# A change to a kernel

A Trainium2 kernel in Tile for eight cores. Each change is traced through the code before it is run; then its result is given, and at the end why.

## The inputs

From the reference program:

~~~python
D_MODEL = 1024
BATCH = 1
SEQ = 1024
DEPTH = 2
HEAD_DIM = 64
N_DIFF_HEADS = 6
DIFF_QK_DIM = HEAD_DIM // 2
N_GQA_HEADS = 6
N_GQA_KV_HEADS = 2
GQA_GROUP = N_GQA_HEADS // N_GQA_KV_HEADS
N_MEM_HEADS = 4
N_MEM = 256
GRID_W = 64
Q_BLOCK = 128
ROPE_THETA = 10000.0
NORM_EPS = 1e-6
DIFF_W = N_DIFF_HEADS * HEAD_DIM
GQA_W = N_GQA_HEADS * HEAD_DIM
GQA_KV_W = N_GQA_KV_HEADS * HEAD_DIM
MEM_W = N_MEM_HEADS * HEAD_DIM
D_MIX = DIFF_W + GQA_W + MEM_W
IN_SIZES = [DIFF_W, DIFF_W, DIFF_W, DIFF_W, GQA_W, GQA_KV_W, GQA_KV_W, GQA_W, MEM_W, MEM_W]
D_IN = sum(IN_SIZES)
IN_OFFSETS = [int(v) for v in np.cumsum(IN_SIZES)[:-1]]
kernel_name = "hybrid_diffattn_axialgqa_memxattn_encoder"
_drawn_inputs = setup_float32
def setup_float32(seed: int = 0) -> dict:
    key = jax.random.key(0)
    ks = jax.random.split(key, 14)
    f32 = jnp.float32
    n = jax.random.normal
    return {
        "x": n(ks[0], (BATCH, SEQ, D_MODEL), f32),
        "mem": n(ks[1], (BATCH, N_MEM, D_MODEL), f32),
        "pre_norm": 1.0 + 0.02 * n(ks[2], (DEPTH, D_MODEL), f32),
        "w_in": n(ks[3], (DEPTH, D_MODEL, D_IN), f32) * D_MODEL ** -0.5,
        "diff_lambda": 0.1 * n(ks[4], (DEPTH, 4, DIFF_QK_DIM), f32),
        "diff_subln": 1.0 + 0.02 * n(ks[5], (DEPTH, HEAD_DIM), f32),
        "gqa_q_norm": 1.0 + 0.02 * n(ks[6], (DEPTH, HEAD_DIM), f32),
        "gqa_k_norm": 1.0 + 0.02 * n(ks[7], (DEPTH, HEAD_DIM), f32),
        "mem_norm": 1.0 + 0.02 * n(ks[8], (DEPTH, D_MODEL), f32),
        "w_mem_kv": n(ks[9], (DEPTH, D_MODEL, 2 * MEM_W), f32) * D_MODEL ** -0.5,
        "w_out": n(ks[10], (DEPTH, D_MIX, D_MODEL), f32) * D_MIX ** -0.5,
        "post_norm": 1.0 + 0.02 * n(ks[11], (DEPTH, D_MODEL), f32),
    }
def setup_float32(seed=0):
    import zlib
    import numpy as np
    out = dict(_drawn_inputs(seed))
    spreads = {}
    factors = {'gqa_q_norm': 8.0,
     'gqa_k_norm': 8.0,
     'mem_norm': 8.0,
     'diff_lambda': 4.883,
     'diff_subln': 8.0}
    for name, (base, spread) in spreads.items():
        noise = np.random.default_rng([zlib.crc32(name.encode()), seed]).standard_normal(out[name].shape)
        drawn = base * np.exp(spread * noise) if base else spread * noise
        out[name] = __import__('jax').numpy.asarray(drawn.astype(out[name].dtype))
    for name, factor in factors.items():
        out[name] = (out[name] * factor).astype(out[name].dtype)
    return out
def setup_inputs():
    return {k: jnp.asarray(v).astype(jnp.bfloat16) for k, v in setup_float32(0).items()}
~~~

## The kernel

This version passes the check below. Parts that the changes do not touch are left out, as marked.

~~~python
import math
from contextlib import ExitStack
import numpy as np
import concourse.bass as bass
from concourse import mybir
F32 = mybir.dt.float32
BF = mybir.dt.bfloat16
FP16 = mybir.dt.float16
AF = mybir.ActivationFunctionType
ALU = mybir.AluOpType
AX = mybir.AxisListType
GROUPS = [list(range(8))]
EPS = 1e-6
DW = 384 + 390
GW = 256 + 130
MW = 260
BIG, TINY = 1e30, 1e-20
# ... lines 18 to 24 left out
def _tables():
    t = np.arange(1024)
    inv = 10000.0 ** (-np.arange(0, 32, 2, dtype=np.float64) / 32)
    def cs(pos):
        a = pos[:, None] * inv[None, :]
        return np.cos(a), np.sin(a)
    lc, ls = cs(t)
    rc, rs = cs(t // 64)
    cc, s_c = cs(t % 64)
# ... lines 34 to 36 left out
def kernel(tc, ins, outs):
    nc = tc.nc
    out = outs[0]
    V, S, P, T = nc.vector, nc.scalar, nc.gpsimd, nc.tensor
    def bc(ap, axis, n):
        a = ap.unsqueeze(axis)
        shape = list(a.shape)
        shape[axis] = n
        return a.to_broadcast(shape)
    table = nc.inline_tensor(_tables(), name="rope_table")
    eyes = nc.inline_tensor(np.eye(128, dtype=np.float16), name="eye_table")
    with ExitStack() as es:
        cp = es.enter_context(tc.sbuf_pool(name="consts", bufs=1))
        wp = es.enter_context(tc.sbuf_pool(name="weights", bufs=1))
        sb = es.enter_context(tc.sbuf_pool(name="work", bufs=2))
        pp = es.enter_context(tc.psum_pool(name="psum", bufs=1))
        ET = mybir.EngineType
        es.enter_context(tc.manual_schedule(engines={ET.PE, ET.Activation, ET.DVE, ET.SP}))
        def ps_s(dt=F32):
            return pp.tile([128, 512 if dt == F32 else 1024], dt, tag="s", bufs=3, name="ps_s")
        def ps_st():
            return pp.tile([128, 2, 512], F32, tag="st", bufs=2, name="ps_st")
        def ps_pv():
            return pp.tile([128, 512], F32, tag="pv", bufs=1, name="ps_pv")
        x0 = cp.tile([128, 1024], BF, name="x0")
# ... lines 62 to 64 left out
        gpre_r = cp.tile([16, 128], BF, name="gpre_r")
# ... lines 66 to 68 left out
        P.dma_start(out=rope[:], in_=table[bass.ds(pid * 128, 128), :])
# ... lines 70 to 80 left out
        def load_w(l, nm):
            lo, hi = cols[nm]
            t = wp.tile([128, 8, hi - lo], BF, tag="w" + nm, name="w" + nm)
            nc.sync.dma_start(out=t[:], in_=srcs[l][:, :, lo:hi])
            ws[l][nm] = t
        def load_wout(l):
            t = wp.tile([128, 8, 1024], BF, tag="wout", name="wout")
            nc.sync.dma_start(out=t[:], in_=ins["w_out"][l, :, :].rearrange("(k p) c -> p k c", p=128))
            wout.append(t)
        ws = [{}, {}]
        wout = []
        for nm in ("dk", "dv", "dq"):
            load_w(0, nm)
        gmem_r = cp.tile([8, 128], BF, name="gmem_r")
        nc.scalar.dma_start(out=gmem_r[:], in_=ins["mem_norm"][0, :].rearrange("(k p) -> k p", p=128))
        gkn = cp.tile([128, 2, 64], BF, name="gkn")
        nc.scalar.dma_start(out=gkn[:], in_=ins["gqa_k_norm"][:, :].partition_broadcast(128))
        gqn = cp.tile([128, 2, 64], BF, name="gqn")
        nc.scalar.dma_start(out=gqn[:], in_=ins["gqa_q_norm"][:, :].partition_broadcast(128))
        sln = cp.tile([128, 2, 64], BF, name="sln")
        nc.scalar.dma_start(out=sln[:], in_=ins["diff_subln"][:, :].partition_broadcast(128))
        dlm = cp.tile([128, 2, 4, 32], BF, name="dlm")
        nc.scalar.dma_start(out=dlm[:], in_=ins["diff_lambda"][:, :, :].partition_broadcast(128))
        load_w(0, "g")
        memt = cp.tile([128, 2, 1024], BF, name="memt")
        nc.sync.dma_start(out=memt[:], in_=ins["mem"][0, :, :].rearrange("(t p) d -> p t d", p=128))
        wmem = cp.tile([128, 8, 128], BF, name="wmem")
        gpost = cp.tile([128, 2, 1024], BF, name="gpost")
# ... lines 109 to 116 left out
        P.memset(mhalf[:], -0.5)
        pd_ = cp.tile([128, DW], FP16, name="pd_")
        pg_ = cp.tile([128, GW], FP16, name="pg_")
        P.memset(pd_[:, 384:], 1.0)
        qbd = cp.tile([128, 3, 4, 128], FP16, name="qbd")
        V.memset(qbd[:], 0.0)
        identb = cp.tile([128, 128], BF, name="identb")
        V.tensor_copy(identb[:], ident[:])
        def rsqrt(ss, n, scale, tag):
            a = sb.tile([128, n], F32, tag=tag + "a", name=tag + "a")
            P.tensor_scalar(a[:], ss, scale, EPS, ALU.mult, ALU.add)
            r = sb.tile([128, n], F32, tag=tag + "r", name=tag + "r")
            P.tensor_tensor(r[:], a[:], mhalf[:, :n], ALU.pow)
            return r
        gT = cp.tile([128, 16], F32, name="gT")
        pt = ps_s(BF)
        T.transpose(pt[:, :16], gpre_r[:], identb[:16, :16])
# ... lines 134 to 139 left out
        ones16 = cp.tile([128, 128], FP16, name="ones16")
        ones32 = cp.tile([1, 128], F32, name="ones32")
        qg = cp.tile([128, 6, 128], FP16, name="qg")
# ... lines 143 to 145 left out
        subg = cp.tile([128, 2, 64], F32, name="subg")
        neglam = cp.tile([128, 2], F32, name="neglam")
        def axial_tables(g, l, scale, nm):
# ... lines 149 to 151 left out
            P.tensor_scalar(gf[:], g[:, l, :], scale, 0.0, ALU.mult, ALU.add)
            P.tensor_tensor(c[:], acos, gf[:], ALU.mult)
# ... lines 154 to 156 left out
            P.tensor_tensor(s4[:, :, 0, :], a4[:, :, 0, :], g4[:, :, 1, :], ALU.mult)
            P.tensor_tensor(s4[:, :, 1, :], a4[:, :, 1, :], g4[:, :, 0, :], ALU.mult)
            return c, s
        big = cp.tile([128, 8 * (DW + GW)], FP16, name="big")
        dall = big[:, 0 : 8 * DW].rearrange("p (r f) -> p r f", r=8)
        gall = big[:, 8 * DW :].rearrange("p (r f) -> p r f", r=8)
        mall = cp.tile([128, 8, MW], FP16, name="mall")
        junk = cp.tile([128, 1024], FP16, name="junk")
        fin = cp.tile([128, 4, 8, 256], BF, name="fin")
        class Exchange:
# ... lines 167 to 173 left out
            def send(self, i, src):
                self.incs[i] = self.c.remote_dma_broadcast_einops(
                    self.dsts[i], src, remote_sem=self.c.sems[i], repeat="R p f -> S p R f"
                )
            def wait(self, i):
                self.c.wait_inc(self.c.sems[i], self.incs[i], acquire=[self.dsts[i]])
            def close(self):
                self.stack.close()
        def proj(hT, w):
            p = ps_s()
            n = w.shape[2]
            for k in range(8):
                T.matmul(p[:, 0:n], lhsT=hT[:, k, :], rhs=w[:, k, :], start=(k == 0), stop=(k == 7))
            return p
        def rope_lin(xs, nb, o):
            x4 = xs.rearrange("p (b t d) -> p b t d", b=nb, t=2)
            t1 = sb.tile([128, nb, 32], FP16, tag="r1", name="r1")
            t2 = sb.tile([128, nb, 2, 16], FP16, tag="r2", name="r2")
            V.tensor_tensor(t1[:], xs.rearrange("p (b d) -> p b d", b=nb), bc(lcos[:], 1, nb), ALU.mult)
            V.tensor_tensor(t2[:, :, 0, :], x4[:, :, 1, :], bc(lsin[:, 0:16], 1, nb), ALU.mult)
            V.tensor_tensor(t2[:, :, 1, :], x4[:, :, 0, :], bc(lsin[:, 16:32], 1, nb), ALU.mult)
            V.tensor_tensor(o, t1[:].rearrange("p b d -> p (b d)"), t2[:].rearrange("p b t d -> p (b t d)"), ALU.add)
        def rope_axial_a(xs, nh, tab, tag):
# ... lines 197 to 199 left out
            V.tensor_tensor(sq[:], x3, x3, ALU.mult)
            ss = sb.tile([128, nh], F32, tag="hss", name="hss")
            V.tensor_reduce(ss[:], sq[:], AX.X, ALU.add)
            r = rsqrt(ss[:], nh, 1.0 / 64, "h" + tag)
            t1 = sb.tile([128, nh, 64], FP16, tag="r1", name="r1")
            t2 = sb.tile([128, nh, 2, 2, 16], FP16, tag="r2", name="r2")
            x5 = xs.rearrange("p (h b t d) -> p h b t d", h=nh, b=2, t=2)
            s4 = s[:].rearrange("p (b t d) -> p b t d", b=2, t=2)
            V.tensor_tensor(t1[:], x3, bc(c[:], 1, nh), ALU.mult)
            for t in range(2):
                V.tensor_tensor(t2[:, :, :, t, :], x5[:, :, :, 1 - t, :], bc(s4[:, :, t, :], 1, nh), ALU.mult)
            t3 = sb.tile([128, nh, 64], FP16, tag="r3", name="r3")
            V.tensor_tensor(t3[:], t1[:], t2[:].rearrange("p h b t d -> p h (b t d)"), ALU.add)
            return t3, r
        def rope_axial_b(tr, o):
            V.tensor_tensor(o, tr[0][:], bc(tr[1][:], 2, 64), ALU.mult)
        def flip(src, cuts, dt=FP16):
            p = ps_s(dt)
            for i, (lo, hi) in enumerate(cuts):
                T.transpose(p[0 : hi - lo, i * 128 : (i + 1) * 128], src[:, lo:hi], ident[:])
            return p
# ... lines 221 to 225 left out
        def mem_norms():
            ss = cp.tile([128, 2], F32, name="mss")
            for t in range(2):
                S.activation(junk[:], memt[:, t, :], AF.Square, accum_out=ss[:, t : t + 1])
            r = rsqrt(ss[:], 2, 1.0 / 1024, "mr")
            pt = ps_s(BF)
            T.transpose(pt[:, :8], gmem_r[:], identb[:8, :8])
            V.tensor_copy(gM[:], pt[:, :8])
            for t in range(2):
                V.tensor_scalar(mn[:, t, :], memt[:, t, :], r[:, t : t + 1], None, ALU.mult)
        def mem_flip(t, half):
            p = flip(mn[:, t, half * 512 : half * 512 + 512], G128)
            V.tensor_tensor(
                hm[:, t, half * 4 : half * 4 + 4, :],
                p[:, 0:512].rearrange("p (k t) -> p k t", k=4),
                bc(gM[:, 4 * half : 4 + 4 * half], 2, 128),
                ALU.mult,
            )
        def mem_proj():
            p = ps_s()
            for t in range(2):
                for k in range(8):
                    T.matmul(
# ... lines 249 to 254 left out
            S.copy(
# ... lines 256 to 258 left out
            P.tensor_scalar(pm[:], vm[:], rope[:, 193:194], 0.0, ALU.mult, ALU.add)
            pk = ps_s()
            for k in range(8):
                T.matmul(pk[:, 0:256], lhsT=wmem[:, k, :], rhs=hm[:, :, k, :], start=(k == 0), stop=(k == 7))
            V.scalar_tensor_tensor(pm[:, 0:256], pk[:, 0:256], rope[:, 192:193], pm[:, 0:256], ALU.mult, ALU.add)
            A.x.send(2, pm[:])
        class Layer:
            pass
        def begin(L, l, xt, idt, dt):
# ... lines 268 to 270 left out
            S.activation(junk[:], xt[:], AF.Square, accum_out=ss[:])
            L.hT = sb.tile([128, 8, 128], FP16, tag="hT", bufs=1, name="hT")
            for half in range(2):
                p = ps_s(dt)
                for j in range(4):
                    k = half * 4 + j
                    T.transpose(p[:, j * 128 : (j + 1) * 128], xt[:, k * 128 : (k + 1) * 128], idt[:])
                V.tensor_tensor(
                    L.hT[:, half * 4 : half * 4 + 4, :],
                    p[:, 0:512].rearrange("p (k t) -> p k t", k=4),
                    bc(gT[:, 8 * l + 4 * half : 8 * l + 4 * half + 4], 2, 128),
                    ALU.mult,
                )
# ... lines 284 to 290 stand in the diff
            L.od = sb.tile([128, 12, 65], F32, tag="od", bufs=1, name="od")
        def diff_kv_1(L):
            p = proj(L.hT, L.w["dk"])
            xdk = sb.tile([128, 384], FP16, tag="xdk", name="xdk")
            S.activation(xdk[:], p[:, 0:384], AF.Copy, scale=L.rstd[:])
            L.kd = sb.tile([128, 384], FP16, tag="kd", name="kd")
            rope_lin(xdk[:], 12, L.kd[:])
        def diff_kv_2(L):
            p = proj(L.hT, L.w["dv"])
            S.activation(
                pd_[:, 384:].rearrange("p (h d) -> p h d", h=6)[:, :, 0:64],
                p[:, 0:384].rearrange("p (h d) -> p h d", h=6),
# ... lines 303 to 305 left out
        def diff_kv_3(L):
            p = flip(L.kd, G128[:3])
            V.tensor_copy(pd_[:, 0:384], p[:, 0:384])
            L.x.send(0, pd_[:])
        def diff_q_1(L):
            p = proj(L.hT, L.w["dq"])
            xdq = sb.tile([128, 384], FP16, tag="xdk", name="xdq")
            S.activation(xdq[:], p[:, 0:384], AF.Copy, scale=L.rstd[:])
            L.qd = sb.tile([128, 384], FP16, tag="kd", name="qd")
            rope_lin(xdq[:], 12, L.qd[:])
        def diff_q_2(L):
            p = flip(L.qd, G128[:3])
            for j in range(4):
                (V.tensor_copy if j % 2 else S.copy)(
                    qbd[32 * j : 32 * j + 32, :, j, :],
                    p[32 * j : 32 * j + 32, 0:384].rearrange("p (g q) -> p g q", g=3),
                )
        def gqa_kv_1(L):
            p = proj(L.hT, L.w["g"])
            xk = sb.tile([128, 128], FP16, tag="xk", name="xk")
            S.activation(xk[:], p[:, 0:128], AF.Copy, scale=L.rstd[:])
            S.activation(
# ... lines 328 to 336 left out
        def gqa_kv_3(L):
            p = flip(L.kg, G64[:2])
            V.tensor_copy(pg_[0:64, 0:256], p[0:64, 0:256])
            L.x.send(1, pg_[:])
        def gqa_q_1(L):
            p = proj(L.hT, L.w["gq"])
            xgq = sb.tile([128, 384], FP16, tag="xgq", name="xgq")
            S.activation(xgq[:], p[:, 0:384], AF.Copy, scale=L.rstd[:])
            L.gq = sb.tile([128, 384], FP16, tag="gq", name="gq")
            L.qr = rope_axial_a(xgq[:], 6, tabs[L.l][0], "q")
        def gqa_q_2(L):
            rope_axial_b(L.qr, L.gq[:].rearrange("p (h d) -> p h d", h=6))
# ... lines 349 to 358 stand in the diff
            S.activation(L.xmq[:], p[:, 0:256], AF.Copy, scale=L.rstd[:])
            gating(L, p[:, 256:512], 768, 1024)
        def mem_q_2(L):
            p = flip(L.xmq, G128[:2])
            for j in range(2):
                V.tensor_copy(
                    qm[64 * j : 64 * j + 64, :, j, :],
                    p[64 * j : 64 * j + 64, 0:256].rearrange("p (h q) -> p h q", h=2),
# ... lines 367 to 375 stand in the diff
        def values(po, pe, kt2, n, v):
            for u in range(2):
                kt = 2 * kt2 + u
                for j in range(n):
                    T.matmul(
                        po[:, j * 65 : (j + 1) * 65],
                        lhsT=pe[:, u, j * 128 : (j + 1) * 128],
                        rhs=v(kt, j),
                        start=(kt == 0 and j == 0),
                        stop=(kt == 7 and j == n - 1),
                        skip_group_check=True,
                    )
        def diff_values(g):
            return lambda kt, j: dall[:, kt, 384 + (2 * g + j // 2) * 65 : 384 + (2 * g + j // 2) * 65 + 65]
        def diff_attention(L, groups, filler):
            steps = [(g, kt2) for g in groups for kt2 in range(4)]
            pes, pos = {}, {}
            def scores(g, kt2):
                st = ps_st()
                for u in range(2):
                    T.matmul(
                        st[:, u, :],
                        lhsT=dall[:, 2 * kt2 + u, g * 128 : (g + 1) * 128],
                        rhs=qbd[:, g, :, :],
                        start=True,
                        stop=True,
                    )
                pe = sb.tile([128, 2, 512], BF, tag="pe", bufs=4, name="pe")
                S.activation(pe[:], st[:], AF.Exp, scale=32.0**-0.5)
                pes[g, kt2] = pe
            scores(*steps[0])
            for i, (g, kt2) in enumerate(steps):
                if i + 1 < len(steps):
                    scores(*steps[i + 1])
                if filler:
                    filler.pop(0)()
                if kt2 == 0:
                    pos[g] = ps_pv()
                values(pos[g], pes[g, kt2], kt2, 4, diff_values(g))
                if kt2 == 3:
# ... lines 416 to 422 stand in the diff
            rl = sb.tile([128, 6], F32, tag="rl", bufs=1, name="rl")
# ... lines 424 to 466 stand in the diff
                        V.tensor_reduce(mx[:, j, hf : hf + 1], p[:], AX.X, ALU.max)
                nmf = sb.tile([128, 4], F32, tag="nmf", bufs=1, name="nmf")
                V.tensor_reduce(nmf[:], mx[:], AX.X, ALU.max, negate=True)
                p = ps_s()
                for j in range(4):
                    T.matmul(
                        p[0:1, j * 128 : (j + 1) * 128], lhsT=nmf[:, j : j + 1], rhs=ident32[:], start=True, stop=True
# ... lines 474 to 480 stand in the diff
                        T.matmul(
                            st[:, u, :], lhsT=ones32[:], rhs=nrf[:], start=True, stop=False, skip_group_check=True
# ... lines 483 to 499 stand in the diff
                p = ps_s()
                for j in range(2):
                    T.matmul(
                        p[:, j * 256 : (j + 1) * 256],
                        lhsT=qm[:, hp, j, :],
                        rhs=mall[:, 4 * L.l + hp, 0:256],
                        start=True,
                        stop=True,
                    )
                V.tensor_reduce(
                    L.nmm[:, 2 * hp : 2 * hp + 2], p[:].rearrange("p (h m) -> p h m", h=2), AX.X, ALU.max, negate=True
                )
        def mem_row(L):
            p = ps_s()
            for h in range(4):
                T.matmul(
                    p[0:1, h * 128 : (h + 1) * 128], lhsT=L.nmm[:, h : h + 1], rhs=ident[:], start=True, stop=True
                )
            L.nrow = sb.tile([1, 512], FP16, tag="nrow", name="nrow")
            S.copy(L.nrow[:], p[0:1, :])
        def mem_scores(L):
            st = ps_st()
            for t in range(2):
                T.matmul(st[:, t, :], lhsT=ones16[0:1, :], rhs=L.nrow[:], start=True, stop=False, skip_group_check=True)
                for hp in range(2):
                    T.matmul(
                        st[:, t, hp * 256 : (hp + 1) * 256],
                        lhsT=mall[:, 4 * L.l + hp, t * 128 : (t + 1) * 128],
                        rhs=qm[:, hp, :, :],
                        start=False,
                        stop=True,
                        skip_group_check=True,
                    )
            L.pem = sb.tile([128, 2, 512], FP16, tag="pem", bufs=1, name="pem")
            S.activation(L.pem[:], st[:], AF.Exp, scale=0.125)
        def mem_values(L):
            po = ps_s()
            for h in range(4):
                for t in range(2):
                    c0 = t * 130 + (h % 2) * 65
                    T.matmul(
                        po[:, h * 65 : (h + 1) * 65],
                        lhsT=L.pem[:, t, h * 128 : (h + 1) * 128],
                        rhs=mall[:, 4 * L.l + 2 + h // 2, c0 : c0 + 65],
                        start=(t == 0),
                        stop=(t == 1),
                    )
            o4 = po[:, 0:260].rearrange("p (h d) -> p h d", h=4)
            rc = sb.tile([128, 4], F32, tag="rc", name="rc")
            V.reciprocal(rc[:], o4[:, :, 64])
            on = sb.tile([128, 4, 64], FP16, tag="on", name="on")
            V.tensor_tensor(on[:], o4[:, :, 0:64], bc(rc[:], 2, 64), ALU.mult)
            P.tensor_tensor(
                L.mixed[:, 768:1024], on[:].rearrange("p h d -> p (h d)"), L.gate[:, 768:1024], ALU.mult
            )
        def gqa_max_steps(L):
            L.mx = [sb.tile([128, 3, 2], F32, tag=f"mx{kv}", name=f"mx{kv}") for kv in range(2)]
            L.nm = [sb.tile([128, 3], FP16, tag=f"nm{kv}", name=f"nm{kv}") for kv in range(2)]
            def step(kv, j, hf):
                def f():
# ... lines 560 to 567 stand in the diff
                    V.tensor_reduce(L.mx[kv][:, j, hf : hf + 1], p[:], AX.X, ALU.max)
                    if j == 2 and hf == 1:
                        V.tensor_reduce(L.nm[kv][:], L.mx[kv][:], AX.X, ALU.max, negate=True)
                return f
            return [step(kv, j, hf) for kv in range(2) for j in range(3) for hf in range(2)]
        def gqa_row(L, kv):
            p = ps_s()
            for j in range(3):
                T.matmul(
                    p[64:65, j * 128 : (j + 1) * 128], lhsT=L.nm[kv][:, j : j + 1], rhs=ident[:], start=True, stop=True
                )
            S.copy(qg[64:65, 3 * kv : 3 * kv + 3, :], p[64:65, 0:384].rearrange("p (n q) -> p n q", n=3))
        def gqa_attention(L, filler):
            steps = [(kv, kt2) for kv in range(2) for kt2 in range(4)]
            pes, pos = {}, {}
            def scores(kv, kt2):
                st = ps_st()
                for u in range(2):
                    T.matmul(
                        st[:, u, 0:384],
                        lhsT=gall[:, 2 * kt2 + u, kv * 128 : (kv + 1) * 128],
                        rhs=qg[:, 3 * kv : 3 * kv + 3, :],
                        start=True,
                        stop=True,
                    )
                pe = sb.tile([128, 2, 384], FP16, tag="pe", bufs=4, name="pe")
                S.activation(pe[:], st[:, :, 0:384], AF.Exp)
                pes[kv, kt2] = pe
            scores(*steps[0])
            for i, (kv, kt2) in enumerate(steps):
                if i + 1 < len(steps):
                    scores(*steps[i + 1])
                if filler:
                    filler.pop(0)()
                if kt2 == 0:
                    pos[kv] = ps_pv()
                values(
                    pos[kv], pes[kv, kt2], kt2, 3, lambda kt, j: gall[:, kt, 256 + kv * 65 : 256 + kv * 65 + 65]
                )
                if kt2 == 3:
                    o3 = pos[kv][:, 0:195].rearrange("p (h d) -> p h d", h=3)
                    rg = sb.tile([128, 3], F32, tag="rg", name="rg")
                    V.reciprocal(rg[:], o3[:, :, 64])
                    for j in range(3):
                        c0 = 384 + (3 * kv + j) * 64
                        V.scalar_tensor_tensor(
                            L.mixed[:, c0 : c0 + 64],
                            o3[:, j, 0:64],
                            rg[:, j : j + 1],
                            L.gate[:, c0 : c0 + 64],
                            ALU.mult,
                            ALU.mult,
                        )
        def fallback(L):
            _, (bad,) = nc.values_load_multi_w_load_instructions(
                L.badi[0:1, 0:1], engines=[ET.PE, ET.Activation, ET.DVE, ET.Pool, ET.SP], min_val=0, max_val=256
# ... lines 624 to 663 stand in the diff
            xn = sb.tile([128, 1024], FP16 if l == 0 else BF, tag=f"xn{l}", bufs=1, name=f"xn{l}")
            npc = 2 if l == 0 else 4
            wd = 1024 // npc
            for q in range(npc):
                cs = slice(q * wd, (q + 1) * wd)
                V.scalar_tensor_tensor(xn[:, cs], yg[:, cs], ry[:], L.xt[:, cs], ALU.mult, ALU.add)
            L.xn = xn
        A = Layer()
        A.x = Exchange([dall, gall, mall[:]])
        begin(A, 0, x0, identb, BF)
        V.tensor_copy(lcos[:], rope[:, 0:32])
        V.tensor_copy(lsin[:], rope[:, 32:64])
        P.memset(pg_[:], 1.0)
        P.memset(vm[:], 1.0)
        tabs = [[None, axial_tables(gkn, 0, 1.0, "k")], [None, None]]
        diff_kv_1(A)
        diff_kv_2(A)
        diff_kv_3(A)
        hold_loads(pd_[0:1, 0:2])
        nc.sync.dma_start(out=wmem[:], in_=ins["w_mem_kv"][0, :, :].rearrange("(k p) c -> p k c", p=128))
        diff_q_1(A)
        gqa_kv_1(A)
        diff_q_2(A)
        gqa_kv_2(A)
        gqa_kv_3(A)
# ... lines 689 to 698 left out
        nc.sync.dma_start(out=gpost[:], in_=ins["post_norm"][:, :].partition_broadcast(128))
        V.memset(ones16[:], 1.0)
        mem_norms()
        V.memset(qg[:], 0.0)
        V.memset(qm[:], 0.0)
        tabs[0][0] = axial_tables(gqn, 0, 0.125, "q")
        P.memset(ones32[:], 1.0)
        P.tensor_copy(ident32[:], ident[:])
        lprod = cp.tile([128, 2, 2, 32], F32, name="lprod")
        P.tensor_tensor(lprod[:], dlm[:, :, 0::2, :], dlm[:, :, 1::2, :], ALU.mult)
        lsum = cp.tile([128, 4], F32, name="lsum")
        lexp = cp.tile([128, 4], F32, name="lexp")
        def lambdas():
            V.tensor_reduce(lsum[:], lprod[:].rearrange("p a b c -> p (a b) c"), AX.X, ALU.add)
            S.activation(lexp[:], lsum[:], AF.Exp)
            for l in range(2):
                li = 0.8 - 0.6 * math.exp(-0.3 * l)
                P.tensor_scalar(subg[:, l, :], sln[:, l, :], 1.0 - li, 0.0, ALU.mult, ALU.add)
                P.tensor_tensor(
                    neglam[:, l : l + 1], lexp[:, 2 * l + 1 : 2 * l + 2], lexp[:, 2 * l : 2 * l + 1], ALU.subtract
                )
                P.tensor_scalar(neglam[:, l : l + 1], neglam[:, l : l + 1], -li, 0.0, ALU.add, ALU.add)
        mem_flip(0, 0)
# ... lines 722 to 727 stand in the diff
            [
                lambda: mem_flip(1, 0),
                lambda: mem_flip(1, 1),
                lambda: mem_proj(),
                lambda: lambdas(),
                lambda: gqa_q_1(A),
# ... lines 734 to 800 stand in the diff
            B.x.send(2 + q, xt[:, q * 256 : (q + 1) * 256])
        for q in range(4):
            B.x.wait(2 + q)
        B.x.close()
        for q in range(4):
            nc.sync.dma_start(out=ov[:, :, q * 256 : (q + 1) * 256], in_=fin[:, q, :, :])
~~~

## The check

Each version is built for the chip and then run in the instruction-level simulator with its race detector on. The run must end, and the outputs must be finite and agree with the reference within bounds. A version can fail by a data race, a semaphore race, a deadlock, NaN or inf, wrong values, a read of memory that it has not written, or a refusal by the build. The simulator fills memory that was never written with NaN and refuses most reads of bytes that still belong to an earlier tile. Tile gives a tile its slot at its first write; tiles of one tag take their slots in the order in which the code first writes them, while other ready work may be reordered; a deadlock over slots is found when the kernel is built.

## Change 1, to the kernel above

~~~diff
--- before.py
+++ after.py
@@ -284,7 +284,7 @@
             L.rstd = rsqrt(ss[:], 1, 1.0 / 1024, "rx")
             L.half_r = sb.tile([128, 1], F32, tag="half_r", name="half_r")
             P.tensor_scalar(L.half_r[:], L.rstd[:], 0.5, 0.0, ALU.mult, ALU.add)
-            L.raw = sb.tile([128, 1024], FP16, tag="raw", bufs=1, name="raw")
+            L.raw = sb.tile([128, 1024], F32, tag="raw", bufs=1, name="raw")
             L.th = sb.tile([128, 1024], FP16, tag="th", bufs=1, name="th")
             L.gate = sb.tile([128, 1024], FP16, tag="gate", bufs=1, name="gate")
             L.mixed = sb.tile([128, 1024], FP16, tag="mixed", bufs=1, name="mixed")
@@ -349,10 +349,19 @@
         def gqa_q_3(L):
             p = flip(L.gq, G64)
             V.tensor_copy(qg[0:64, :, :], p[0:64, 0:768].rearrange("p (h q) -> p h q", h=6))
-        def gating(L, p, lo, hi):
+        def gating(L, p, lo, hi, g=None):
             S.activation(L.th[:, lo:hi], p, AF.Tanh, scale=L.half_r[:])
-            V.tensor_scalar(L.raw[:, lo:hi], p, L.half_r[:], None, ALU.mult)
-            V.scalar_tensor_tensor(L.gate[:, lo:hi], L.th[:, lo:hi], 1.0, L.raw[:, lo:hi], ALU.add, ALU.mult)
+            V.scalar_tensor_tensor(L.raw[:, lo:hi], L.th[:, lo:hi], 1.0, p, ALU.add, ALU.mult)
+            if g is None:
+                P.tensor_scalar(L.gate[:, lo:hi], L.raw[:, lo:hi], L.half_r[:], 0.0, ALU.mult, ALU.add)
+            else:
+                P.tensor_scalar(L.raw[:, lo:hi], L.raw[:, lo:hi], L.half_r[:], 0.0, ALU.mult, ALU.add)
+                P.tensor_tensor(
+                    L.gate[:, lo:hi].rearrange("p (h d) -> p h d", h=6),
+                    L.raw[:, lo:hi].rearrange("p (h d) -> p h d", h=6),
+                    g,
+                    ALU.mult,
+                )
         def mem_q_1(L):
             p = proj(L.hT, L.w["m"])
             L.xmq = sb.tile([128, 256], FP16, tag="xmq", name="xmq")
@@ -367,9 +376,7 @@
                 )
         def diff_gate(L):
             p = proj(L.hT, L.w["dg"])
-            gating(L, p[:, 0:384], 0, 384)
-            g6 = L.gate[:, 0:384].rearrange("p (h d) -> p h d", h=6)
-            P.tensor_tensor(g6, g6, bc(subg[:, L.l, :], 1, 6), ALU.mult)
+            gating(L, p[:, 0:384], 0, 384, bc(subg[:, L.l, :], 1, 6))
         def gqa_gate(L):
             p = proj(L.hT, L.w["gg"])
             gating(L, p[:, 0:384], 384, 768)
@@ -416,7 +423,7 @@
                     V.tensor_copy(
                         L.od[:, 4 * g : 4 * g + 4, :], pos[g][:, 0:260].rearrange("p (j d) -> p j d", j=4)
                     )
-        def diff_finish(L):
+        def diff_finish_1(L):
             rd = sb.tile([128, 12], F32, tag="rd", bufs=1, name="rd")
             V.reciprocal(rd[:], L.od[:, :, 64])
             L.rd = rd
@@ -424,43 +431,47 @@
             r2 = rd[:].rearrange("p (h t) -> p h t", t=2)
             V.tensor_scalar(rl[:], r2[:, :, 1], neglam[:, L.l : L.l + 1], None, ALU.mult)
             o5 = L.od[:].rearrange("p (h t) d -> p h t d", t=2)
-            d1 = sb.tile([128, 6, 64], F32, tag="d1", bufs=1, name="d1")
+            L.d1 = sb.tile([128, 6, 64], F32, tag="d1", bufs=1, name="d1")
             d2 = sb.tile([128, 6, 64], F32, tag="d2", bufs=1, name="d2")
-            V.tensor_tensor(d1[:], o5[:, :, 0, 0:64], bc(r2[:, :, 0], 2, 64), ALU.mult)
             P.tensor_tensor(d2[:], o5[:, :, 1, 0:64], bc(rl[:], 2, 64), ALU.mult)
-            V.tensor_tensor(d1[:], d1[:], d2[:], ALU.add)
-            V.tensor_tensor(d2[:], d1[:], d1[:], ALU.mult)
+            V.tensor_tensor(L.d1[:], o5[:, :, 0, 0:64], bc(r2[:, :, 0], 2, 64), ALU.mult)
+            L.d2 = d2
+        def diff_finish_2(L):
+            V.tensor_tensor(L.d1[:], L.d1[:], L.d2[:], ALU.add)
+            V.tensor_tensor(L.d2[:], L.d1[:], L.d1[:], ALU.mult)
             ssd = sb.tile([128, 6], F32, tag="ssd", bufs=1, name="ssd")
-            V.tensor_reduce(ssd[:], d2[:], AX.X, ALU.add)
-            rr = rsqrt(ssd[:], 6, 1.0 / 64, "d")
+            V.tensor_reduce(ssd[:], L.d2[:], AX.X, ALU.add)
+            L.rr = rsqrt(ssd[:], 6, 1.0 / 64, "d")
             g6 = L.gate[:, 0:384].rearrange("p (h d) -> p h d", h=6)
-            V.tensor_tensor(d1[:], d1[:], g6, ALU.mult)
+            V.tensor_tensor(L.d1[:], L.d1[:], g6, ALU.mult)
+        def diff_finish_3(L):
             V.tensor_tensor(
-                L.mixed[:, 0:384].rearrange("p (h d) -> p h d", h=6), d1[:], bc(rr[:], 2, 64), ALU.mult
+                L.mixed[:, 0:384].rearrange("p (h d) -> p h d", h=6), L.d1[:], bc(L.rr[:], 2, 64), ALU.mult
             )
-        def diff_check(L):
+        def diff_check_1(L):
             ext = sb.tile([128, 2], F32, tag="ext", name="ext")
             V.tensor_reduce(ext[:, 0:1], L.od[:, :, 64], AX.X, ALU.max)
             V.tensor_reduce(ext[:, 1:2], L.rd[:], AX.X, ALU.max)
-            bad16 = sb.tile([128, 2], FP16, tag="bad16", name="bad16")
-            V.tensor_scalar(bad16[:, 0:1], ext[:, 0:1], BIG, None, ALU.is_gt)
-            V.tensor_scalar(bad16[:, 1:2], ext[:, 1:2], 1.0 / TINY, None, ALU.is_gt)
+            L.bad16 = sb.tile([128, 2], FP16, tag="bad16", name="bad16")
+            V.tensor_scalar(L.bad16[:, 0:1], ext[:, 0:1], BIG, None, ALU.is_gt)
+            V.tensor_scalar(L.bad16[:, 1:2], ext[:, 1:2], 1.0 / TINY, None, ALU.is_gt)
+        def diff_check_2(L):
             p = ps_s()
-            T.matmul(p[0:1, 0:2], lhsT=ones16[:, 0:1], rhs=bad16[:], start=True, stop=True)
+            T.matmul(p[0:1, 0:2], lhsT=ones16[:, 0:1], rhs=L.bad16[:], start=True, stop=True)
             badf = sb.tile([1, 1], F32, tag="badf", name="badf")
             V.tensor_reduce(badf[:], p[0:1, 0:2], AX.X, ALU.add)
             L.badi = sb.tile([1, 1], mybir.dt.int32, tag="badi", name="badi")
             V.tensor_copy(L.badi[:], badf[:])
         def diff_exact(L):
-            for g in range(3):
+            with tc.For_i(0, 3, 1) as g:
                 mx = sb.tile([128, 4, 2], F32, tag="mxf", bufs=1, name="mxf")
                 for j in range(4):
                     for hf in range(2):
                         p = ps_s()
                         T.matmul(
                             p[:],
-                            lhsT=qbd[:, g, j, :],
-                            rhs=dall[:, 4 * hf : 4 * hf + 4, g * 128 : (g + 1) * 128],
+                            lhsT=qbd[:, bass.ds(g, 1), j, :].rearrange("p a q -> p (a q)"),
+                            rhs=dall[:, 4 * hf : 4 * hf + 4, bass.ds(g * 128, 128)],
                             start=True,
                             stop=True,
                         )
@@ -474,7 +485,7 @@
                     )
                 nrf = sb.tile([1, 512], F32, tag="nrf", bufs=1, name="nrf")
                 S.copy(nrf[:], p[0:1, :])
-                po = ps_pv()
+                po = ps_s()
                 for kt2 in range(4):
                     st = ps_st()
                     for u in range(2):
@@ -483,17 +494,23 @@
                         )
                         T.matmul(
                             st[:, u, :],
-                            lhsT=dall[:, 2 * kt2 + u, g * 128 : (g + 1) * 128],
-                            rhs=qbd[:, g, :, :],
+                            lhsT=dall[:, 2 * kt2 + u, bass.ds(g * 128, 128)],
+                            rhs=qbd[:, bass.ds(g, 1), :, :],
                             start=False,
                             stop=True,
                             skip_group_check=True,
                         )
-                    pe = sb.tile([128, 2, 512], BF, tag="pe", bufs=4, name="pe")
+                    pe = sb.tile([128, 2, 512], BF, tag="pef", bufs=1, name="pef")
                     S.activation(pe[:], st[:], AF.Exp, scale=32.0**-0.5)
-                    values(po, pe, kt2, 4, diff_values(g))
-                V.tensor_copy(L.od[:, 4 * g : 4 * g + 4, :], po[:, 0:260].rearrange("p (j d) -> p j d", j=4))
-            diff_finish(L)
+                    values(
+                        po, pe, kt2, 4, lambda kt, j: dall[:, kt, bass.ds(384 + 65 * (j // 2) + g * 130, 65)]
+                    )
+                V.tensor_copy(
+                    L.od[:, bass.ds(g * 4, 4), :], po[:, 0:260].rearrange("p (j d) -> p j d", j=4)
+                )
+            diff_finish_1(L)
+            diff_finish_2(L)
+            diff_finish_3(L)
         def mem_max(L):
             L.nmm = sb.tile([128, 4], FP16, tag="nmm", name="nmm")
             for hp in range(2):
@@ -560,8 +577,8 @@
                     p = ps_s()
                     T.matmul(
                         p[:],
-                        lhsT=qg[0:64, 3 * kv + j, :],
-                        rhs=gall[0:64, 4 * hf : 4 * hf + 4, kv * 128 : (kv + 1) * 128],
+                        lhsT=qg[:, 3 * kv + j, :],
+                        rhs=gall[:, 4 * hf : 4 * hf + 4, kv * 128 : (kv + 1) * 128],
                         start=True,
                         stop=True,
                     )
@@ -624,40 +641,42 @@
             )
             with tc.If(bad > 0, preferred_fallthrough_block=False):
                 diff_exact(L)
+            mix_begin(L)
+        order = [0, 1, 2, 3, 6, 7, 4, 5]
+        def mix_begin(L):
+            L.mT = sb.tile([128, 8, 128], FP16, tag="mT", bufs=1, name="mT")
+        def mix_turn(L, lo, hi):
+            p = flip(L.mixed, [(k * 128, (k + 1) * 128) for k in order[lo:hi]])
+            n = (hi - lo) // 2
+            for i, eng in ((0, S.copy), (1, V.tensor_copy)):
+                eng(
+                    L.mT[:, lo + n * i : lo + n * i + n, :],
+                    p[:, 128 * n * i : 128 * n * (i + 1)].rearrange("p (k t) -> p k t", k=n),
+                )
+        def mix_mm(L, hf, lo, hi):
+            if lo == 0 and hf == 0:
+                L.yps = [ps_s(), ps_s()]
+            for i in range(lo, hi):
+                T.matmul(
+                    L.yps[hf][:],
+                    lhsT=L.mT[:, i, :],
+                    rhs=wout[L.l][:, order[i], hf * 512 : (hf + 1) * 512],
+                    start=(i == 0),
+                    stop=(i == 7),
+                    skip_group_check=True,
+                )
         def out_proj(L):
             l = L.l
-            mT = sb.tile([128, 8, 128], FP16, tag="mT", bufs=1, name="mT")
-            order = [6, 7, 0, 1, 2, 3, 4, 5]
-            def turn(q):
-                p = flip(L.mixed, [(k * 128, (k + 1) * 128) for k in order[4 * q : 4 * q + 4]])
-                for i, eng in ((0, S.copy), (1, V.tensor_copy)):
-                    eng(
-                        mT[:, 4 * q + 2 * i : 4 * q + 2 * i + 2, :],
-                        p[:, 256 * i : 256 * i + 256].rearrange("p (k t) -> p k t", k=2),
-                    )
-            yps = [ps_s(), ps_s()]
-            def mm(hf, lo, hi):
-                for i in range(lo, hi):
-                    T.matmul(
-                        yps[hf][:],
-                        lhsT=mT[:, i, :],
-                        rhs=wout[l][:, order[i], hf * 512 : (hf + 1) * 512],
-                        start=(i == 0),
-                        stop=(i == 7),
-                        skip_group_check=True,
-                    )
-            turn(0)
-            turn(1)
+            mix_turn(L, 6, 8)
             sy = sb.tile([128, 2], F32, tag="sy", name="sy")
             yg = sb.tile([128, 1024], F32, tag="yg", bufs=1, name="yg")
-            def half(hf):
+            mix_mm(L, 0, 6, 8)
+            S.activation(junk[:, 0:512], L.yps[0][:], AF.Square, accum_out=sy[:, 0:1])
+            mix_mm(L, 1, 6, 8)
+            S.activation(junk[:, 512:1024], L.yps[1][:], AF.Square, accum_out=sy[:, 1:2])
+            for hf in range(2):
                 cs = slice(hf * 512, (hf + 1) * 512)
-                S.activation(junk[:, 0:512], yps[hf][:], AF.Square, accum_out=sy[:, hf : hf + 1])
-                V.tensor_tensor(yg[:, cs], yps[hf][:], gpost[:, l, cs], ALU.mult)
-            mm(0, 0, 8)
-            half(0)
-            mm(1, 0, 8)
-            half(1)
+                V.tensor_tensor(yg[:, cs], L.yps[hf][:], gpost[:, l, cs], ALU.mult)
             sy1 = sb.tile([128, 1], F32, tag="sy1", name="sy1")
             P.tensor_tensor(sy1[:], sy[:, 0:1], sy[:, 1:2], ALU.add)
             ry = rsqrt(sy1[:], 1, 1.0 / 1024, "ry")
@@ -722,6 +741,7 @@
         mem_flip(0, 1)
         A.x.wait(0)
         steps = gqa_max_steps(A)
+        take = lambda n: [steps.pop(0)() for _ in range(n)]
         diff_attention(
             A,
             [0, 1, 2],
@@ -734,67 +754,75 @@
                 lambda: mem_q_1(A),
                 lambda: gqa_q_2(A),
                 lambda: (gqa_q_3(A), A.x.wait(1)),
-                lambda: (mem_q_2(A), steps.pop(0)()),
-                lambda: (steps.pop(0)(), steps.pop(0)()),
-                lambda: (diff_gate(A), steps.pop(0)()),
-                lambda: (gqa_gate(A), steps.pop(0)(), steps.pop(0)()),
+                lambda: (mem_q_2(A), take(1)),
+                lambda: (diff_gate(A), take(1)),
+                lambda: (gqa_gate(A), take(1)),
+                lambda: take(2),
             ],
         )
-        gqa_row(A, 0)
+        take(1)
         tabs[1] = [axial_tables(gqn, 1, 0.125, "q"), axial_tables(gkn, 1, 1.0, "k")]
         for nm in ("dk", "dv", "dq", "g", "gq", "m", "dg", "gg"):
             load_w(1, nm)
+        def second_half(L):
+            diff_finish_1(L)
+            diff_check_1(L)
+            gqa_row(L, 0)
+            gqa_attention(
+                L,
+                [
+                    lambda: take(2),
+                    lambda: (take(len(steps)), diff_check_2(L)),
+                    lambda: (gqa_row(L, 1), diff_finish_2(L)),
+                    lambda: (mem_max(L), diff_finish_3(L)),
+                    lambda: (fallback(L), mem_row(L)),
+                    lambda: (mix_turn(L, 0, 4), mem_scores(L)),
+                    lambda: (mem_values(L), mix_mm(L, 0, 0, 4)),
+                    lambda: (mix_mm(L, 1, 0, 4), mix_turn(L, 4, 6)),
+                ],
+            )
+            mix_mm(L, 0, 4, 6)
+            mix_mm(L, 1, 4, 6)
+            out_proj(L)
         A.x.wait(2)
-        gqa_attention(
-            A,
-            [
-                lambda: (steps.pop(0)(), steps.pop(0)(), steps.pop(0)()),
-                lambda: (steps.pop(0)(), steps.pop(0)(), steps.pop(0)()),
-                lambda: gqa_row(A, 1),
-                lambda: mem_max(A),
-                lambda: mem_row(A),
-                lambda: mem_scores(A),
-                lambda: diff_finish(A),
-                lambda: mem_values(A),
-            ],
-        )
-        diff_check(A)
+        second_half(A)
         A.x.close()
-        fallback(A)
-        out_proj(A)
         load_wout(1)
         B = Layer()
         B.x = Exchange([dall, gall] + [fin[:, q, :, :] for q in range(4)])
         begin(B, 1, A.xn, ident, FP16)
+        P.memset(qg[64:65, :, :], 0.0)
         diff_kv_1(B)
         diff_kv_2(B)
         diff_kv_3(B)
         diff_q_1(B)
         gqa_kv_1(B)
         diff_q_2(B)
-        mem_q_1(B)
+        gqa_q_1(B)
         gqa_kv_2(B)
         gqa_kv_3(B)
-        gqa_q_1(B)
-        mem_q_2(B)
-        mem_max(B)
-        diff_gate(B)
         gqa_q_2(B)
-        mem_row(B)
-        gqa_gate(B)
-        gqa_q_3(B)
-        mem_scores(B)
-        mem_values(B)
+        B.x.wait(0)
         steps = gqa_max_steps(B)
-        B.x.wait(0)
-        B.x.wait(1)
-        diff_attention(B, [0, 1, 2], [steps.pop(0) for _ in range(12)])
-        gqa_row(B, 0)
-        gqa_row(B, 1)
-        diff_finish(B)
-        gqa_attention(B, [lambda: diff_check(B)])
-        fallback(B)
-        out_proj(B)
+        diff_attention(
+            B,
+            [0, 1, 2],
+            [
+                lambda: mem_q_1(B),
+                lambda: gqa_q_3(B),
+                lambda: diff_gate(B),
+                lambda: (mem_q_2(B), B.x.wait(1)),
+                lambda: take(1),
+                lambda: take(1),
+                lambda: gqa_gate(B),
+                lambda: take(1),
+                lambda: take(1),
+                lambda: take(1),
+                lambda: take(1),
+                lambda: take(1),
+            ],
+        )
+        second_half(B)
         xt = B.xn
         ov = out[0, :, :].rearrange("(r p) d -> p r d", p=128)
         for q in range(4):
~~~

### Trace

1. Hunks in order.
 - `L.raw`: FP16 to F32, +2 KiB per partition, one slot.
 - `gating`: the product is formed from PSUM `p` on VectorE, then scaled on GpSimd; optional broadcast `g`.
 - `diff_gate`: passes `subg` as `g`.
 - `diff_finish` in three parts, `diff_check` in two; `L.d1`, `L.d2`, `L.rr`, `L.bad16` carried.
 - `diff_exact`: a runtime `For_i` over `g` with `bass.ds` slices; `po` from tag `s`; new tag `pef`.
 - `gqa_max_steps`: operands over all 128 partitions.
 - `out_proj` split into `mix_begin`, `mix_turn`, `mix_mm`; new `order`; `L.yps` held longer.
 - Driver: `take`, `second_half`, reordered fillers, later `A.x.close()`, new `P.memset(qg[64:65, :, :], 0.0)`.

2. Gating. `V.scalar_tensor_tensor(L.raw[:, lo:hi], L.th[:, lo:hi], 1.0, p, ALU.add, ALU.mult)` gives (th+1)·p, with one PSUM input. The Trainium skill allows a VectorE instruction one tensor input from PSUM and denies GpSimd any. The GpSimd lines name only `L.raw`, `L.half_r`, `L.gate` and `g`, all SBUF. Multiplying by `half_r` afterwards gives the old product, and `g` multiplies as the old second line did. `subg` is written by `lambdas()`, filler 3 of A; `diff_gate(A)` is filler 9.

3. Does the full-partition maximum pick up stray rows? `qg` is zeroed by `V.memset(qg[:], 0.0)`, and `gqa_q_3` fills rows 0 to 63 only. Row 64 is written by `gqa_row`. `gall` rows 64 up are the finite values from `P.memset(pg_[:], 1.0)` in columns 0:256, since `gqa_kv_3` writes `pg_[0:64, 0:256]`. So rows 64 to 127 add 0·1 while row 64 of `qg` is zero. `gqa_row(L, 0)` writes heads 0 to 2; the kv=1 steps read heads 3 to 5, and `gqa_row(L, 1)` follows `take(len(steps))`. For B, row 64 would still hold A's maxima, but `P.memset(qg[64:65, :, :], 0.0)` precedes every B step in the code. Tile's tracking orders it after A's score reads and before B's reads.

4. Counts. A's diff fillers: five printed before `mem_q_1`, then `mem_q_1`, `gqa_q_2`, `gqa_q_3` with wait 1, and four more: 12, for 3×4 steps. Takes: 1+1+1+2 = 5, then `take(1)` makes 6, exactly kv=0, so `L.nm[0]` is written before `gqa_row(L, 0)`. Left: 6, taken as 2 and 4. B: 12 fillers; takes 2, then 5, total 7; left 5, taken as 2 and 3. `take` and `second_half` read the enclosing `steps`, which is rebound before B's first take. In B the first take follows `gqa_q_3(B)` (filler 1) and `B.x.wait(1)` (filler 3).

5. Second half, fillers 0 to 7 against 8 steps. Scores for step 4 (kv=1) are emitted at i=3 before filler 3; `gqa_row(L, 1)` is filler 2. `diff_check_2` (1) precedes `fallback` (4). `diff_finish_3` (3) precedes it too, so the rerun inside `If` overwrites `mixed[:, 0:384]` afterwards, before `mix_turn(L, 0, 4)` (5).

6. Does `mix_turn` read `mixed` before it is written? `order[0:4]` = 0..3, columns 0:512. Columns 384:576 come from kv=0, finished at i=3; filler 5 is later. `order[4:6]` = 6, 7, columns 768:1024, written by `mem_values` at filler 6; the turn is filler 7. `order[6:8]` = 4, 5, columns 512:768, completed by kv=1 at i=7 after the last filler; `out_proj` comes after. Every chunk is written first. In `mix_turn`, n=2 copies 256 columns per engine, n=1 copies 128. `wout` is indexed by `order[i]` and `mT` by `i`, so contraction chunks match.

7. Slots of tag `s` (three, one bank each; `st` takes four banks, `pv` one, in all eight). At filler 5 the turn takes X, `mem_values` takes Y, `L.yps[0]` takes Z. Filler 7: `L.yps[1]` takes X, freed by the turn's two copies; `mix_turn(4, 6)` takes Y, freed by VectorE's reads of `po`; `mix_turn(6, 8)` takes Y again. Could the waits form a cycle? The Y readers (`V.reciprocal`, `V.tensor_tensor`) are emitted at filler 6 and need only the earlier matmuls. The copies on ScalarE need transposes already ahead of them. No instruction waits for a later one on its own queue, given that slots come from a free pool.

8. Are the `yps` sums disturbed in between? `first_mm` clears only its own 2 KiB bank; the transposes, `pv` and `st` sit in other banks. `start=(i == 0)` fires once per half, and i runs 0..3, 4..5, 6..7. ScalarE's squares and VectorE's products read the same banks; the Trainium skill says such overlap is an error, and Tile serialises two engines on one bank.

9. `st` and `pe`. At filler 4 steps 4 and 5 have their exponentials emitted, so both `st` slots can free; `pe` holds two live tiles of four, and the fallback uses its own `pef`. `mem_scores` at filler 5 takes the `st` slot of step 5. `pos[1]` first writes after filler 4, so `pv` is not contested.

10. `diff_exact`. g=0: `dall` columns 0:128, values at 384; g=1: 128:256, 514; g=2: 256:384, values at 384+65+260 = 709 to 774 = `DW`, in bounds. `L.od` rows 0, 4, 8, four each. `qbd[:, bass.ds(g, 1), j, :]` rearranges to [128, 128]. `values` writes 260 of 512 fp32 columns of `po`, starting once. `rd`, `d1`, `d2` are reallocated in one-slot tags inside the `If`, but the outer ones have no access after filler 3. Does a loop inside `If` under manual scheduling build? The printed lines show no rule against it.

11. Rope tiles in B: `gqa_q_1` now runs before `gqa_kv_2`, so two `r3` tiles may live; `work` has `bufs=2`, and `gqa_q_2` releases the second before another is made.

12. `A.x.close()` now follows A's last reads of `dall` and `gall`, before `Exchange([dall, gall] + ...)` for B; the class body is left out. All three A waits precede `second_half(A)`. `wout[1]` is appended before B. Space grows by about 4 KiB (`raw`, `pef`); the total cannot be formed.

13. Weighing. No step ends in a fault. The riskiest new access is the maximum's read of `qg` row 64 in layer B, closed by `P.memset(qg[64:65, :, :], 0.0)`; next is the held pair `L.yps` in three slots, closed by step 7. The residual doubt is the build of the runtime loop inside `If`. The version is expected to pass.

Verdict before the run: it passes the check (chance of passing: 77 in 100).

### Result

The version passed the check.

## Why change 1 passed

A near version deadlocked:

~~~text
concourse.bass_interp.DeadlockException: Deadlock detected!
Tile pe_907 (needed by I-854, BassTileConditionalBlock from kernel.py::642) is waiting for a slot of tag 'pe' (without tag= or offset=, a tile's tag is its name) of pool 'work' (bufs=4); only 2 of that tag's slots are held (by pe_812, pe_838), but this control-flow block can't start until as many are free as its body uses.
If the tiles on a line above must be live at the same time, raise bufs= for their tag or give some of them another tag.
Core 0, ins I-983, InstMatmult from kernel.py::532 deadlocked waiting for instruction I-909, InstMatmult from kernel.py::387 to start in instruction I-983
[cut]
~~~

From that version to this one:

~~~diff
--- before.py
+++ after.py
@@ -501,5 +501,5 @@
                             skip_group_check=True,
                         )
-                    pe = sb.tile([128, 2, 512], BF, tag="pe", bufs=4, name="pe")
+                    pe = sb.tile([128, 2, 512], BF, tag="pef", bufs=1, name="pef")
                     S.activation(pe[:], st[:], AF.Exp, scale=32.0**-0.5)
                     values(
~~~

The easiest place to break is `fallback(L)`, which change 1 moved into `gqa_attention` as filler 4. At i=4 `scores` has been emitted for steps 4 and 5, but their `values` calls come later, so two `pe` tiles are still held when the `If` begins. The line that keeps it right is `pe = sb.tile([128, 2, 512], BF, tag="pef", bufs=1, name="pef")`: the rerun takes its slots from a tag that nothing outside holds.

The near version used tag `pe` with `bufs=4`. Its message states the deciding rule: the control-flow block "can't start until as many are free as its body uses". The body makes four `pe` tiles, one per kt2. Only pe_812 and pe_838 were held, likely the tiles of steps 4 and 5, leaving two free. Those two are released only by `values` matmuls that come after the block in code order, an order that `manual_schedule` fixes on PE here, so neither side can start. I-909, on which I-983 waits, is likely a `values` matmul inside the block, which cannot start.

In the passing kernel `diff_exact` also used `pe`, but `fallback(A)` and `fallback(B)` stood after `gqa_attention`, when no `pe` tile was held.

On a chip. No chip run of this version is shown, and a pass in the simulator leaves that open.

The trace in hindsight. Step 9 decided it: "`pe` holds two live tiles of four, and the fallback uses its own `pef`". The recount agrees with the two tiles in the message. The step lacks the rule that a block waits for all the slots its body uses, and step 13 ranked `qg` row 64 and `L.yps` above this place. Step 7 tested slot cycles for tag `s` without asking what the `If` body demands at once; at filler 4 the `s` tiles outside it are short-lived and `L.yps` is first written at filler 6. The pass settles the doubts of steps 10 and 13 on building a loop inside the `If`. Steps 11 and 12 rested partly on left-out lines: `gqa_kv_2` and the `Exchange` body.

To carry over. When a conditional block is moved between the producers and consumers of a pipelined tag, count the slots of each tag its body uses against those held outside at that point, since the message shows the block waits for all of them before it starts.
